# A change to a kernel

A Trainium2 kernel in Tile. Each change is traced through the code before it is run; then its result is given, and at the end why.

## The inputs

From the reference program:

~~~python
D_MODEL = 1024
BATCH = 1
SEQ = 512
DEPTH = 1
HEAD_DIM = 64
FOX_HEADS = 8
NSA_HEADS = 8
NSA_KV_HEADS = 2
CMP_BLOCK = 32
CMP_STRIDE = 16
CMP_HIDDEN = 256
SLC_BLOCK = 64
SLC_TOPK = 16
WINDOW = 512
Q_BLOCK = 128
N_GROUPS = 4
EXPERTS_PER_GROUP = 4
N_EXPERTS = N_GROUPS * EXPERTS_PER_GROUP
TOP_K_IN_GROUP = 2
D_EXPERT = 512
RMS_EPS = 1e-6
NEG_INF = -1e30
FORCE_SCORE = 1e4
FOX_W = FOX_HEADS * HEAD_DIM
NSA_W = NSA_HEADS * HEAD_DIM
NSA_KV_W = NSA_KV_HEADS * HEAD_DIM
IN_COLS = (FOX_W, FOX_W, FOX_W, FOX_HEADS,
           NSA_W, NSA_KV_W, NSA_KV_W, NSA_KV_W, NSA_KV_W, NSA_KV_W, NSA_KV_W, 3 * NSA_HEADS,
           D_MODEL, D_MODEL)
D_IN = sum(IN_COLS)
GRID_W = 64
EPS = 1e-6
NEG_INF_2 = -1e30
NA_HEADS = 8
NA_HEAD_DIM = 64
NA_WIN_H = 8
NA_WIN_W = 16
NA_QBLOCK_W = 16
NA_BAND_W = NA_QBLOCK_W + NA_WIN_W
NA_WIDTH = NA_HEADS * NA_HEAD_DIM
MLA_HEADS = 8
MLA_QK_NOPE = 64
MLA_QK_ROPE = 32
MLA_V_DIM = 64
MLA_Q_LORA = 256
MLA_KV_LORA = 128
MLA_QBLOCK = 128
def setup_inputs(seed=0):
    out = dict(first_inputs(seed))
    for name, value in second_inputs(seed + 1).items():
        if name != "x":
            out[name + "_2"] = value
    return out
def setup_inputs(seed=0):
    import zlib
    import numpy as np
    out = dict(_drawn_inputs(seed))
    spreads = {}
    factors = {'fox_q_g': 8.0,
     'fox_k_g': 4.316,
     'nsa_q_g': 8.0,
     'nsa_k_g': 7.517,
     'cmp_k_pos': 2.889,
     'b_group': 2.86,
     'b_router': 8.0,
     'mla_q_norm_g_2': 2.893,
     'ffn2_post_g_2': 3.368}
    for name, (base, spread) in spreads.items():
        noise = np.random.default_rng([zlib.crc32(name.encode()), seed]).standard_normal(out[name].shape)
        drawn = base * np.exp(spread * noise) if base else spread * noise
        out[name] = __import__('jax').numpy.asarray(drawn.astype(out[name].dtype))
    for name, factor in factors.items():
        out[name] = (out[name] * factor).astype(out[name].dtype)
    return out
~~~

## The kernel

This version passes the check below. Parts that the changes do not touch are left out, as marked.

~~~python
import math
from contextlib import ExitStack
import numpy as np
import concourse.bass as bass
import concourse.tile as tile
from concourse import mybir
from concourse._compat import with_exitstack
F32 = mybir.dt.float32
F32R = mybir.dt.float32r
BF = mybir.dt.bfloat16
I32 = mybir.dt.int32
AF = mybir.ActivationFunctionType
OP = mybir.AluOpType
PSUM = bass.MemoryType.PSUM
DRAM = bass.MemoryType.DRAM
AX = mybir.AxisListType
S, D, P = 512, 1024, 128
NT = S // P
KD = D // P
# ... lines 20 to 23 left out
NEXP, DEXP = 16, 512
# ... lines 25 to 29 left out
def first_then_second_block(ctx: ExitStack, tc: tile.TileContext, a: dict, out: bass.AP, stop=None):
    nc = tc.nc
    sb = ctx.enter_context(tc.tile_pool(name="sb", bufs=1))
# ... lines 33 to 40 left out
        return sb.tile(list(shape), dt, tag=tag or n, name=n, bufs=bufs)
    def unit(shape, dt=F32, name="u"):
        return T(shape, dt, tag="u", bufs=12, name=name)
    def w4(shape, dt=F32, name="w4"):
        return T(shape, dt, tag="w4", bufs=3, name=name)
# ... lines 46 to 69 left out
    def copy(o, i):
        flip[0] += 1
        if flip[0] % 2:
            nc.scalar.copy(o, i)
        else:
            nc.vector.tensor_copy(o, i)
# ... lines 76 to 78 left out
    def load(name, shape, src=None, q=None):
        t = T(shape, name=name)
        (q or nc.gpsimd).dma_start(t, a[name] if src is None else src)
        return t
    zero_b = T([P, 512], BF, name="zero_b")
    for tag, n, bufs in (("u", 2 * D, 12), ("gain", D, 1), ("raw", 2240, 4), ("w2", 512, 4), ("arena", 1280, 1),
                         ("w4", D, 3), ("whi", 2240, 2), ("wlo", 2240, 2)):
        T([P, n], F32R if tag in ("whi", "wlo") else F32, tag=tag, bufs=bufs, name="room")
# ... lines 87 to 92 left out
    def mm3(o, lh, ll, rh, rl, start, stop, skip=False):
        nc.tensor.matmul(o, lh, rh, start=start, stop=False, skip_group_check=skip)
        nc.tensor.matmul(o, ll, rh, start=False, stop=False, skip_group_check=skip)
        last_mm[0] = nc.tensor.matmul(o, lh, rl, start=False, stop=stop, skip_group_check=skip).ins
    def wraw(src, k, n, rows="(k p) n -> p k n", raw=None):
        raw = T([P, 2240], tag="raw", bufs=4) if raw is None else raw
        rv = raw[:, :k * n].rearrange("p (k n) -> p k n", k=k)
        nc.sync.dma_start(rv, src.rearrange(rows, p=P))
        return rv
    lo_eng = [nc.vector]
    def wsplit(rv, eng=None, room=None):
        k, n = rv.shape[1], rv.shape[2]
        hi, lo = room or [T([P, 2240], F32R, tag=t, bufs=2) for t in ("whi", "wlo")]
        hv = hi[:, :k * n].rearrange("p (k n) -> p k n", k=k)
        lv = lo[:, :k * n].rearrange("p (k n) -> p k n", k=k)
        h = max(1, k // 2)
        for k0 in range(0, k, h):
            sl = slice(k0, min(k, k0 + h))
            nc.scalar.copy(hv[:, sl], rv[:, sl])
            (eng or lo_eng[0]).tensor_sub(lv[:, sl], rv[:, sl], hv[:, sl])
        return hv, lv
    def wchunk(src, k, n):
        return wsplit(wraw(src, k, n))
    class Chunk:
        def __init__(self, src, k, n, room=None, rows="(k p) n -> p k n", parts=None):
            self.new_parts = parts
            self.src, self.k, self.n, self.room, self.raw, self.parts = src, k, n, room, None, None
            self.rows = rows
        def load(self, raw=None):
            if self.raw is None:
                self.raw = wraw(self.src(), self.k, self.n, self.rows, raw)
        def __call__(self, eng=None):
            if self.parts is None and self.room:
                self.parts = [r.rearrange("p (k n) -> p k n", k=self.k) for r in self.room]
                src = self.src().rearrange(self.rows, p=P)
                for k, n in ((k, n) for k in range(self.k) for n in range(0, self.n, 512)):
                    m = min(512, self.n - n)
                    raw, hv, lv = w2([P, m], name="wr"), *(w[:, k, n:n + m] for w in self.parts)
                    nc.sync.dma_start(raw, src[:, k, n:n + m])
                    nc.scalar.copy(hv, raw)
                    nc.vector.tensor_sub(lv, raw, hv)
            elif self.parts is None:
                self.load()
                self.parts = wsplit(self.raw, eng, self.new_parts and self.new_parts())
            return self.parts
    def newton(v, n):
        p = v.shape[0]
        nh = T([p, n], tag="rs_n", bufs=3)
        nc.vector.tensor_scalar(nh, v, -0.5, None, op0=OP.mult)
        y = T([p, n], tag="rs_y", bufs=3)
        t = T([p, n], tag="rs_t", bufs=3)
        nc.vector.tensor_scalar(y.bitcast(I32), v.bitcast(I32), -0.5, float(0x5F3759DF), op0=OP.mult, op1=OP.add)
# ... lines 145 to 155 left out
    def rsqrt(ssq, n, dim):
        v = T([ssq.shape[0], n], tag="rs_v", bufs=4)
        nc.vector.tensor_scalar(v, ssq, 1.0 / dim, EPS, op0=OP.mult, op1=OP.add)
        return newton(v, n)
    def gain(name, early=False):
        g = w4([P, D], name="gain") if early else T([P, D], tag="gain", name="gain")
        nc.gpsimd.dma_start(g, bcast(name, D))
        return g
    def sumsq(x, scratch, scale=1.0):
        s = T([P, 1], tag="ssq", bufs=12)
        nc.scalar.activation(scratch, x, AF.Square, scale=scale, accum_out=s)
# ... lines 167 to 173 left out
    def rms_tok(x, g, n=D, ahead=True):
# ... lines 175 to 180 left out
        h = w4([P, n], name="hn")
# ... lines 182 to 189 left out
    def rms_pair(xs, g):
# ... lines 191 to 193 left out
        for j, x in enumerate(xs):
            hs.append(w4([P, D], name="hn"))
            nc.vector.tensor_tensor(hs[j][:, halves[0]], x[:, halves[0]], g[:, halves[0]], op=OP.mult)
            for c, cs in enumerate(halves):
                sq = nc.scalar.activation(w2([P, 512], BF, name="sqj"), x[:, cs], AF.Square, scale=1.0 / 32,
                                          accum_out=ss[:, c, j:j + 1])
# ... lines 200 to 206 left out
        return hs, (sq.ins, mul.ins)
    def feature_major(src, i, dst, k0=0, tag="t"):
        n = src.shape[1] // P
        for h in range(0, n, 4):
# ... lines 211 to 214 left out
            hi, lo = dst[(k0 + h) // 4]
            ks = (k0 + h) % 4
            tv = t[:, :m * P].rearrange("p (k t) -> p k t", k=m)
            o = hi[:, ks:ks + m, i * P:(i + 1) * P]
            last = nc.scalar.copy(o, tv), nc.vector.tensor_sub(lo[:, ks:ks + m, i * P:(i + 1) * P], tv, o)
        return last
    def fm_tiles(n=2, name="fm"):
        return [(unit([P, 4, S], F32R, name + "h"), unit([P, 4, S], F32R, name + "l")) for _ in range(n)]
    class Norm:
        def __init__(self, g, name, ahead=True):
            self.g, self.name, self.ahead, self.z, self.t = g, name, ahead, None, {}
        def begin(self):
            self.g = gain(self.g, True)
        def prep(self, i, x):
            self.t[i] = rms_tok(x, self.g, ahead=self.ahead)
        def prep2(self, i, x):
            (self.t[i], self.t[i + 1]), ins = rms_pair([x[:, j] for j in range(2)], self.g)
            return ins
# ... lines 233 to 241 left out
    def fm_at(z, k, sl=slice(0, S)):
        return z[k // 4][0][:, k % 4, sl], z[k // 4][1][:, k % 4, sl]
# ... lines 244 to 249 left out
    def feat_mm(p, z, wh, wl, m, sl=slice(0, S)):
        for k in range(KD):
            h, l = fm_at(z, k, sl)
            mm3(p[:, sl], wh[:, k, m * P:(m + 1) * P], wl[:, k, m * P:(m + 1) * P], h, l, k == 0, k == KD - 1,
                sl.stop - sl.start < S)
# ... lines 255 to 274 left out
    nc.scalar.activation(early, zero_b[:, 0:1], AF.Square)
# ... lines 276 to 310 left out
    def work_areas():
        t = T([P, 2240], tag="raw", bufs=4, name="attn_a")
        u = T([P, 2240], tag="raw", bufs=4, name="attn_b")
# ... lines 314 to 320 left out
    class Quad:
        def __init__(self, areas):
            self.areas, self.p = areas, {}
        def softmax(self, e, x, s, w, in1, scale, gate=None):
            sp = self.areas[0].next()[:, :w]
            mn, sm, rc = (T([P, 1], tag=t, bufs=8) for t in ("mn", "sm", "rc1"))
            nc.vector.tensor_tensor_reduce(out=sp, in0=s[:, :w], in1=in1, scale=scale, scalar=BIG,
                                           op0=OP.add, op1=OP.min, accum_out=mn)
            nc.scalar.activation(sp, sp, AF.Exp, bias=mn, scale=-1.0, accum_out=sm)
            nc.vector.reciprocal(rc, sm)
            if gate is not None:
                nc.vector.tensor_tensor(rc, rc, gate, op=OP.mult)
            nc.gpsimd.tensor_tensor(sp, sp, rc.to_broadcast([P, w]), op=OP.mult)
# ... lines 334 to 349 left out
    def softmax(sp, s, w, in1, scale, sums):
        mn = T([P, 1], tag="mn", bufs=8)
        nc.vector.tensor_tensor_reduce(out=sp[:, :w], in0=s[:, :w], in1=in1, scale=scale, scalar=BIG,
                                       op0=OP.add, op1=OP.min, accum_out=mn)
        nc.scalar.activation(sp[:, :w], sp[:, :w], AF.Exp, bias=mn, scale=-1.0, accum_out=sums)
# ... lines 355 to 365 left out
    def raw_heads(nh, done, mul=None):
        raw = w4([P, NT, 256], name="qraw")
        sq = w4([P, NT, 256], name="qsq")
        n = nh * HD
        def ev(i, p):
            nc.scalar.copy(raw[:, i, :n], p[:, :n])
            nc.scalar.activation(sq[:, i, :n], p[:, :n], AF.Square)
# ... lines 373 to 376 left out
            nc.vector.tensor_reduce(ss, sq[:, i2, :n].rearrange("p i (h d) -> p i h d", h=nh), AX.X, OP.add)
            r = rsqrt(ss.rearrange("p i h -> p (i h)"), 2 * nh, HD)
            rv = r.rearrange("p (i h) -> p i h", i=2)
            if mul is not None:
                nc.vector.tensor_tensor(rv, rv, mul[:, None, :].to_broadcast([P, 2, nh]), op=OP.mult)
            done(i2, raw[:, i2, :n].rearrange("p i (h d) -> p i h d", h=nh),
                 rv[:, :, :, None].to_broadcast([P, 2, nh, HD]))
        return raw, sq, ev
# ... lines 385 to 392 left out
    nc.vector.tensor_tensor(zf, fg[:, :, 0:8], bf[:, None, :].to_broadcast([P, NT, 8]), op=OP.add)
    ab = T([P, NT, 8], name="ab")
    nc.scalar.activation(ab, zf, AF.Abs)
    nc.scalar.activation(ab, ab, AF.Exp, scale=-1.0)
    nc.scalar.activation(ab, ab, AF.Ln, bias=1.0)
    lf = T([P, NT, 8], name="lf")
    nc.vector.scalar_tensor_tensor(lf, zf, 0.0, ab, op0=OP.min, op1=OP.subtract)
# ... lines 400 to 417 left out
    def fox(g):
# ... lines 419 to 421 left out
        def scaled(i2, rw, rv):
            nc.vector.tensor_tensor(rw, rw, rv, op=OP.mult)
# ... lines 424 to 434 left out
        def doubled(i2, rw, rv):
            for e in range(2):
                nc.vector.tensor_tensor(dup[:, i2, :, e], rw, rv, op=OP.mult)
        tok_proj(C_FK + 256 * g, 256, raw_heads(4, doubled)[2])
        kT = [unit([P, 2, 2, S], F32R, name="fkT") for _ in range(2)]
        def post_k():
            for h in range(4):
# ... lines 442 to 446 left out
                nc.vector.scalar_tensor_tensor(u[:, 1], t, gf, u[:, 0].bitcast(F32), op0=OP.mult, op1=OP.subtract)
# ... lines 448 to 457 left out
        areas = Many(areas1[0].slots[:1] + areas1[0].slots[-1:] + [Slots(w4([P, D], name="attn_c"), 2)]), areas1[1]
        hi, lo = oT_f[0]
        for pr in range(2):
            o = bank("o")
            for i0 in (2, 0):
# ... lines 463 to 473 left out
                def finish(qd=qd, o=o, i0=i0, pr=pr):
# ... lines 475 to 478 left out
                    nc.scalar.copy(hi[:, 2 * g + pr, c], o[:, c])
                    nc.vector.tensor_sub(lo[:, 2 * g + pr, c], o[:, c], hi[:, 2 * g + pr, c])
# ... lines 481 to 498 left out
    kcT = w4([P, 2, S], name="kcT")
# ... lines 500 to 506 left out
    for g in range(2):
        hl = unit([P, NT, 4, 2, HD], F32R, name="nqhl")
        def scaled(i2, rw, rv, hl=hl):
            nc.vector.tensor_tensor(rw, rw, rv, op=OP.mult)
            nc.scalar.copy(hl[:, i2, :, 0], rw)
            nc.vector.tensor_sub(hl[:, i2, :, 1], rw, hl[:, i2, :, 0])
        raw, sq, ev = raw_heads(4, scaled, inv_slope[:, 4 * g:4 * g + 4])
# ... lines 514 to 525 left out
    for b, c, n in ((0, C_KS, 256), (1, C_KW, 280)):
        def doubled(i2, rw, rv):
            dup = sq[:, i2].rearrange("p i (g e d) -> p i g e d", g=2, e=2)
            for e in range(2):
                nc.vector.tensor_tensor(dup[:, :, :, e], rw, rv, op=OP.mult)
        raw, sq, ev0 = raw_heads(2, doubled)
# ... lines 532 to 538 left out
        def post(sq=sq, u=u):
            for g in range(2):
# ... lines 541 to 544 left out
                nc.vector.scalar_tensor_tensor(u[:, g, 1], t, gk_prod, u[:, g, 0].bitcast(F32), op0=OP.mult,
                                               op1=OP.subtract)
# ... lines 547 to 555 left out
    kc2 = w4([P, 2, 2, 224], F32R, name="kc2")
# ... lines 557 to 562 left out
    for m, nm in ((0, "k"), (1, "v")):
        posT = T([P, 16], tag="posT", bufs=2)
        nc.sync.dma_start(posT, a[f"cmp_{nm}_pos"])
        blk = w4([P, 16, 2, 32], name="blk")
        nc.gpsimd.memset(blk, 0.0)
        x2 = x2u[:, m]
        for g in range(2):
            nc.vector.tensor_tensor(blk[:, :, g, 0:31], bass.AP(tensor=x2.tensor, offset=x2.offset + g * S,
                                                               ap=[list(x2.ap[0]), [2, 16], [16, 31]]),
                                    posT[:, :, None].to_broadcast([P, 16, 31]), op=OP.add)
# ... lines 573 to 601 left out
        if m == 0:
# ... lines 603 to 609 left out
            nc.scalar.activation(kd[:, 0], ck, AF.Square, accum_out=cq)
# ... lines 611 to 619 left out
        else:
            gd = w2([P, 2, 2, 4, 32], name="gd")
            for ht in range(2):
                nc.vector.tensor_copy(gd[:, ht], gh[:, ht * 64:(ht + 1) * 64].rearrange("p (g n) -> p g n", g=2)
                                      [:, :, None, :].to_broadcast([P, 2, 4, 32]))
# ... lines 625 to 635 left out
    scT = w4([P, 2, S], name="scT")
# ... lines 637 to 643 left out
    for i in range(NT):
# ... lines 645 to 648 left out
        nc.vector.tensor_tensor(sc, s[:, :256].rearrange("p (h n) -> p h n", h=8),
                                cbias[:, i:i + 1, :].to_broadcast([P, 8, 32]), op=OP.add)
        mx = T([P, 8], tag="cmx", bufs=2)
        nc.vector.tensor_reduce(mx, sc, AX.X, OP.max)
        nc.vector.tensor_tensor(sc, sc, mx[:, :, None].to_broadcast([P, 8, 32]), op=OP.subtract)
        nc.vector.tensor_tensor(sc, sc, nslope[:, :, None].to_broadcast([P, 8, 32]), op=OP.mult)
        nc.scalar.activation(sc, sc, AF.Exp)
        sm = T([P, 8], tag="csm", bufs=2)
        nc.vector.tensor_reduce(sm, sc, AX.X, OP.add)
        rc = T([P, 8], tag="rc8", bufs=4)
        nc.vector.reciprocal(rc, sm)
# ... lines 660 to 670 left out
        for g in range(2):
            nc.vector.tensor_tensor(occ[:, i].rearrange("p (k g d) -> p g k d", k=4, g=2)[:, g],
                                    o[:, 256 * g:256 * (g + 1)].rearrange("p (k d) -> p k d", k=4),
                                    rc[:, 4 * g:4 * g + 4, None].to_broadcast([P, 4, HD]), op=OP.mult)
    areas1 = Many(areas1[0].slots[:1] + areas1[0].slots[-1:] + [Slots(w4([P, D], name="attn_c"), 2)]), areas1[1]
    hi, lo = oT_n[0]
    for i in reversed(range(NT)):
# ... lines 678 to 682 left out
        for b in range(2):
            for pr in range(2):
# ... lines 685 to 692 left out
                def finish(qd=qd, o=o, i=i, b=b, pr=pr, iq=iq):
                    qd.values(o, 256 * pr, [[vkv[:, b, j, e * HD:(e + 1) * HD] for j in range(i + 1)]
                                            for e in range(2)], False, b == 1)
                    if (b, pr) == (1, 1):
                        ov = o.rearrange("p (k t) -> p k t", k=4)
                        nc.scalar.copy(hi[:, :, iq], ov)
                        nc.vector.tensor_sub(lo[:, :, iq], ov, hi[:, :, iq])
# ... lines 700 to 708 left out
    def up_weights(w, jj):
# ... lines 710 to 712 left out
        raw = T([P, 2240], tag="raw", bufs=4)
        rv = raw[:, :1024].rearrange("p (k n) -> p k n", k=4)
        for e in range(2):
            nc.sync.dma_start(rv[64 * e:64 * (e + 1)], src.rearrange("(e k d) n -> e d k n", e=2, k=4)[e])
        return rv
    for jj in range(4):
        prod = {}
        for b, w, oT in ((0, "w_fox_up", oT_f), (1, "w_nsa_up", oT_n)):
            wh, wl = wsplit(up_weights(w, jj))
            hi, lo = oT[0]
            for m in range(2):
                p = bank("s" if m else "mm")
                for k in range(4):
                    mm3(p, wh[:, k, m * P:(m + 1) * P], wl[:, k, m * P:(m + 1) * P], hi[:, k], lo[:, k], k == 0, k == 3)
# ... lines 727 to 730 left out
        for m in range(2):
            j = 2 * jj + m
            hi, lo = mixT[j // 4]
            pa, pb = prod[0, m], prod[1, m]
            nc.vector.tensor_tensor(pa, pa, pb, op=OP.add)
            nc.scalar.activation(hi[:, j % 4], pa, AF.Copy, scale=0.5)
            nc.vector.scalar_tensor_tensor(lo[:, j % 4], pa, 0.5, hi[:, j % 4].bitcast(F32), op0=OP.mult,
                                           op1=OP.subtract)
# ... lines 739 to 754 left out
    A = arena("moe")
# ... lines 756 to 758 left out
    nc.vector.tensor_reduce(fold, ident.rearrange("p (a j) -> p j a", a=4), AX.X, OP.add)
# ... lines 760 to 763 left out
    nc.vector.tensor_tensor(wr, wr, g_T[:, :, None].to_broadcast([P, KD, 32]), op=OP.mult)
# ... lines 765 to 781 left out
    lgg, lge = A([NT, 4]), A([NT, 16])
    info, val = T([P, NT, 16, 5], BF, name="info"), A([NT, 16])
    nc.vector.tensor_copy(val, rowid[:, :, None].to_broadcast([P, NT, 16]))
    for c in range(2):
        nc.vector.tensor_copy(info[:, :, :, c], val)
        if c == 0:
            nc.vector.tensor_tensor(val, val, info[:, :, :, c], op=OP.subtract)
    g_ffn = gain("norm_ffn_g")
    xgs = []
    def route(i):
# ... lines 792 to 795 left out
        hi, lo = th[i // 2][:, i % 2], tl[i // 2][:, i % 2]
        tt = w4([P, KD, P], name="tt")
        for h in range(2):
            cs = slice(512 * h, 512 * (h + 1))
            nc.vector.tensor_tensor(xg[:, cs].rearrange("t (k p) -> t p k", k=4),
                                    x[:, cs].rearrange("t (p k) -> t p k", k=4),
                                    g_ffn[:, cs].rearrange("t (p k) -> t p k", k=4), op=OP.mult)
            p = bank("t")
            for k in range(4):
# ... lines 805 to 811 stand in the diff
            b = 32 * (k % 4)
            nc.tensor.matmul(p[b:b + 32, :P], wr[:, k], tt[:, k], start=k < 4, stop=k >= 4, skip_group_check=True)
        lt = w2([P, P], name="lt")
        nc.scalar.copy(lt, p[:, :P])
        p = bank("t")
        nc.tensor.matmul(p[:, :32], lt, fold, start=True, stop=True)
        for o, c in ((lge, slice(4, 20)), (lgg, slice(0, 4))):
            nc.vector.scalar_tensor_tensor(o[:, i], p[:, c], r, br[:, c], op0=OP.mult, op1=OP.add)
# ... lines 820 to 828 stand in the diff
    def expert_weights(sel, room=None, deep=True):
        rows = "(p k) n -> p k n"
        def more():
            return [unit([P, 2048], F32R, name="wx") for _ in range(2)]
        return ([Chunk(lambda w=w, q=q: sel(w)[512 * q:512 * (q + 1), :], 4, 512, room, rows,
                       more if q and deep else None) for w in ("w_gate", "w_up") for q in range(2)]
                + [Chunk(lambda r=r: sel("w_down").rearrange("(p q) n -> p q n", p=P)[:, 2 * r:2 * r + 2], 2, D, room,
                         "p k n -> p k n") for r in range(2)])
    def rt(shape):
        return A([NT] + shape)
    def argmax(v, mx, oh, ix):
        io = iota[:, None, 0:4].to_broadcast(list(v.shape))
        nc.vector.tensor_reduce(mx, v, AX.X, OP.max)
        nc.vector.tensor_tensor(oh, v, mx[:, :, None].to_broadcast(list(v.shape)), op=OP.is_lt)
        nc.vector.scalar_tensor_tensor(oh, oh, 8.0, io, op0=OP.mult, op1=OP.add)
        nc.vector.tensor_reduce(ix, oh, AX.X, OP.min)
        nc.vector.tensor_tensor(oh, io, ix[:, :, None].to_broadcast(list(v.shape)), op=OP.is_equal)
    gm, gi, oh_g = A([NT]), A([NT]), rt([4])
    mxs, oh_e = [A([NT * 4]) for _ in range(2)], [A([NT * 4, 4]) for _ in range(2)]
    ei, e2 = A([NT * 4]), A([NT * 4, 4])
    ehb = T([P, NT, 16], BF, name="ehb")
    pos = rt([16])
    def experts_of(ts):
        argmax(lgg[:, ts], gm[:, ts], oh_g[:, ts], gi[:, ts])
        es = slice(4 * ts.start, 4 * ts.stop)
        v = lge[:, ts].rearrange("p i (g e) -> p (i g) e", g=4)
        argmax(v, mxs[0][:, es], oh_e[0][:, es], ei[:, es])
        nc.vector.scalar_tensor_tensor(e2[:, es], oh_e[0][:, es], NEG, v, op0=OP.mult, op1=OP.add)
        argmax(e2[:, es], mxs[1][:, es], oh_e[1][:, es], ei[:, es])
        nc.vector.tensor_tensor(e2[:, es], oh_e[0][:, es], oh_e[1][:, es], op=OP.add)
        og = oh_g[:, ts].rearrange("p i g -> p (i g)")[:, :, None]
        return nc.vector.tensor_tensor(ehb[:, ts].rearrange("p i (g e) -> p (i g) e", g=4), e2[:, es],
                                       og.to_broadcast(list(e2[:, es].shape)), op=OP.mult).ins
# ... lines 862 to 870 left out
    def one_hots(oh, i, posx):
        for j in range(2):
            ins = nc.vector.tensor_scalar(oh[:, i, j * P:(j + 1) * P], iota[:, 1:], posx(i, j), None, op0=OP.is_equal)
        return ins.ins
    def gather_mm(p, k, oh, tiles=(3,)):
        for kk in range(2):
            cs = slice((k + kk) * P, (k + kk + 1) * P)
            for i in tiles:
                for src in (th, tl):
                    nc.tensor.matmul(p[:, kk * 256:(kk + 1) * 256], src[i // 2][:, i % 2, cs], oh[:, i],
                                     start=src is th and i == 0 and kk == 0, stop=src is tl and i == NT - 1,
                                     skip_group_check=True)
    def pos_0(i, j):
        return pos[:, i, j:j + 1]
    early, first_oh, last_route = slice(0, 3), [], []
    def route_all(i):
        if i == 3:
            experts_of(early)
        last_route.append(route(i))
        if i == 3:
            ranks(early)
            first_oh.append(w4([P, NT, 256], F32R, name="oh"))
            for t in range(3):
                one_hots(first_oh[0], t, pos_0)
    weights = [expert_weights(lambda w, e=e: a[w][e], None, e > 0) for e in range(NEXP)]
    proj_residual(a["w_out"], mixT, add_x, route_all)
    if stop == "x1":
        dump(x1)
        return
    for c in range(4):
# ... lines 901 to 908 stand in the diff
    last_t = slice(3, 4)
    experts_of(last_t)
    ranks(last_t)
    cp = bank("o")
    for i in range(NT):
        ins = nc.tensor.matmul(cp[:, :16], ones_b, ehb[:, i, :], start=i == 0, stop=i == NT - 1)
    with tc.issue_after(ins.ins):
        for k in (2, 3):
# ... lines 917 to 955 stand in the diff
            nc.scalar.copy(t[:, j // 2, 512 * (j % 2):512 * (j % 2 + 1)], zero_b)
    class Pair:
        def __init__(self, posx, infox, oh, xt=None):
            self.posx, self.infox, self.oh, self.xt = posx, infox, oh, xt
            self.xh, self.xl = None, None
        def select(self):
            for i in range(NT):
                one_hots(self.oh, i, self.posx)
        def rows(self):
            ohb = self.oh.bitcast(BF).rearrange("p i (s two) -> p i s two", two=2)
            self.ip = ip = bank("t")
            for j in range(2):
                for i in range(NT):
                    nc.tensor.matmul(ip[:, 5 * j:5 * j + 5], ohb[:, i, j * P:(j + 1) * P, 1], self.infox(i, j),
                                     start=i == 0, stop=i == NT - 1)
        def fetch(self):
            iv = self.ip[:, :10].rearrange("p (j c) -> p j c", j=2)
            sm = T([P, 2, 2], tag="msum", bufs=5)
            nc.vector.tensor_reduce(sm[:, :, 0], iv[:, :, 0:2], AX.X, OP.add)
            nc.vector.tensor_reduce(sm[:, :, 1], iv[:, :, 2:5], AX.X, OP.add)
            idx = T([P, 2], I32, tag="idx", bufs=5)
            nc.vector.tensor_scalar(idx, sm[:, :, 0], float(S), None, op0=OP.add)
            self.meta = [(idx[:, j:j + 1], sm[:, j, 1:2]) for j in range(2)]
            if self.xt is not None:
                for j in range(2):
                    nc.gpsimd.indirect_dma_start(
                        out=self.xt[:, j], out_offset=None, in_=xg_d,
                        in_offset=bass.IndirectOffsetOnAxis(ap=self.meta[j][0], axis=0), bounds_check=S - 1,
                        oob_is_err=False)
        def room(self):
            self.xh, self.xl = unit([P, KD, 256], F32R, name="xh"), unit([P, KD, 256], F32R, name="xl")
        def turn(self, j, h):
            if self.xh is None:
                self.room()
            t = bank("t")
            for k in range(4):
                nc.tensor.transpose(t[:, k * P:(k + 1) * P], self.xt[:, j, (4 * h + k) * P:(4 * h + k + 1) * P], ident)
            tv = t.rearrange("p (k t) -> p k t", k=4)
            o = slice(4 * h, 4 * h + 4), slice(j * P, (j + 1) * P)
            def split():
                nc.scalar.copy(self.xh[:, o[0], o[1]], tv)
# ... lines 997 to 1003 stand in the diff
        acc = []
        for q, tag in ((0, "mm"), (2, "s")):
            p = bank(tag)
            for c in range(2):
                wh, wl = ws[q + c]()
                if rest:
                    rest()
                for k in range(4):
                    mm3(p, xh[:, 4 * c + k, sl], xl[:, 4 * c + k, sl], wh[:, k], wl[:, k], c + k == 0, c == 1 and k == 3)
                rest = steps.pop(0)() if steps else None
            acc.append(p)
        sl, hd = w2([P, DEXP], name="sl"), w2([P, DEXP], name="hd")
# ... lines 1016 to 1022 stand in the diff
                nc.tensor.transpose(t[:, f * P:(f + 1) * P], hd[:, f * P:(f + 1) * P], ident)
            ht = w4([P, 2, 4, P], F32R, name="ht")
            tv = t.rearrange("p (f t) -> p f t", f=4)
            nc.scalar.copy(ht[:, 0], tv)
            nc.vector.tensor_sub(ht[:, 1], tv, ht[:, 0])
            return ht
        return turned
# ... lines 1030 to 1033 left out
    def expert_out(ht, ws, idx, room=unit, mid=lambda: None):
        ys = room([P, D], name="ys")
        ps2 = [bank("o") for _ in range(2)]
        for r in range(2):
            wh, wl = ws[4 + r]()
            while after and r == 0:
                (after.pop(0) or int)()
            for c in range(2):
                down(ps2[c], ht, r, c, wh, wl)
                if r == c == 0:
                    nxt = mid()
                if r:
                    nc.scalar.copy(ys[:, c * 512:(c + 1) * 512], ps2[c])
        nc.gpsimd.indirect_dma_start(out=y_d, out_offset=bass.IndirectOffsetOnAxis(ap=idx, axis=0),
                                     in_=ys, in_offset=None, bounds_check=S - 1, oob_is_err=False, compute_op=OP.add)
        return nxt
    def pair_of(e):
        oh = (w4([P, NT, 256], F32R, name="oh") if e == NEXP - 2
              else first_oh[0] if e == 0 else T([P, NT, 256], F32R, tag="gain", name="oh"))
        return Pair(lambda i, j: pos[:, i, e + j:e + j + 1], lambda i, j: info[:, i, e + j, :], oh,
                    fetched[e // 2 % 2] if e else None)
    pair = pair_of(0)
    pair.room()
    for k in range(0, KD, 2):
        p = pbanks[k // 2]
        gather_mm(p, k, first_oh[0])
# ... lines 1060 to 1067 stand in the diff
        with tc.For_i(0, 3 * NEXP // 2, 1) as it:
            eb = T([P, 3], tag="eb", bufs=2)
            nc.gpsimd.dma_start(eb, a["c_eb"][bass.ds(it, 1)].rearrange("o p c -> (o p) c"))
            tm = ov[0]
            px = ov[1]
            ix = ov[2]
            ixb = T([P, NT, 2, 5], BF, tag="selib")
            sel = ov[3]
            for j in range(2):
                nc.vector.tensor_scalar(sel[:, j], iota[:, 0:16], eb[:, j:j + 1], None, op0=OP.is_equal)
                sj = sel[:, j:j + 1].to_broadcast([P, NT, 16])
                nc.vector.tensor_tensor(tm, pos, sj, op=OP.mult)
                nc.vector.tensor_reduce(px[:, :, j], tm, AX.X, OP.add)
                for c in range(5):
                    nc.vector.tensor_tensor(tm, info[:, :, :, c], sj, op=OP.mult)
                    nc.vector.tensor_reduce(ix[:, :, j, c], tm, AX.X, OP.add)
            nc.vector.tensor_scalar(px, px, eb[:, 2:3], None, op0=OP.subtract)
            nc.vector.tensor_copy(ixb, ix)
            more = Pair(lambda i, j: px[:, i, j:j + 1], lambda i, j: ixb[:, i, j, :],
                        w4([P, NT, 256], F32R, name="oh"), fetched[0])
            more.select()
            more.rows()
            more.fetch()
            for j in range(2):
                for h in range(2):
                    more.turn(j, h)()
            e0 = (it % (NEXP // 2)) * 2
# ... lines 1095 to 1101 stand in the diff
    def fetch_steps(e):
        def begin():
            pairs[e] = pair_of(e)
            pairs[e].select()
        def rows():
            pairs[e].rows()
            return pairs[e].fetch
        return [begin, rows]
    for e in range(NEXP - 1):
        j, steps = e % 2, []
# ... lines 1112 to 1128 stand in the diff
    x2 = [unit([P, 2, D], name="x2") for _ in range(2)]
    for i in range(NT):
        nc.sync.dma_start(x2[i // 2][:, i % 2], y_d[i * P:(i + 1) * P, :])
    for c in range(2):
        f1_in[c].load()
    parts = []
    norm_1 = Norm(gain("ffn1_pre_g_2"), "f1z")
    for j, (ht, ws) in enumerate((before[:2], (last, weights[NEXP - 1]))):
        t = bank("t")
        for i in range(NT):
            nc.tensor.transpose(t[:, i * P:(i + 1) * P], pair.oh[:, i, j * P:(j + 1) * P].bitcast(F32), ident)
# ... lines 1140 to 1143 left out
        for r in range(2):
            wh, wl = ws[4 + r]()
# ... lines 1146 to 1151 left out
        parts += [(ohT, ysp[:, 0]), (ohT, ysp[:, 1])]
    def last_products(i):
        adds = []
        for c in range(2):
            cs = slice(512 * c, 512 * (c + 1))
            p = bank("mm" if c else "s")
            for n, (ohT, y) in enumerate(parts):
# ... lines 1159 to 1163 left out
        for add in last_products(i):
            add()
    square, product = norm_1.prep2(0, x2[0])
    with tc.issue_after(square):
        f1_in[0]()
    adds = [last_products(i) for i in (2, 3)]
    with tc.issue_after(product):
        for add in adds:
# ... lines 1172 to 1174 left out
    with tc.issue_after(done[1].ins):
        for add in adds:
            add[0]()
    with tc.issue_after(done[0].ins):
# ... lines 1179 to 1188 left out
    def half_done(f, g, cs, scale, src=None):
        src = f[:, cs] if src is None else src
# ... lines 1191 to 1193 left out
    def ffn(h, norm, win_, wdown, post, name, begin, done):
        part = [unit([P, 2, D], name=name + "p") for _ in range(2)]
        for fh, (t0, t1) in enumerate(((0, 3), (3, 7), (7, 11))):
            hid = []
            for t in range(t0, t1):
# ... lines 1199 to 1210 left out
                for c in range(2):
                    if t:
                        w = win_[2 * t + c]()
                    for m in range(2):
# ... lines 1215 to 1217 left out
                        if c == 0:
                            sl = w2([P, S], name="sl")
                            nc.scalar.activation(sl, p, AF.Silu)
                            acc.append(sl)
                        else:
                            sl = acc[m]
                            nc.vector.tensor_tensor(sl, p, sl, op=OP.mult)
                            nc.scalar.copy(hu[:, m, 0], sl)
                            nc.vector.tensor_sub(hu[:, m, 1], sl, hu[:, m, 0])
# ... lines 1227 to 1229 left out
            if fin:
                gp = gain(post)
                begin()
# ... lines 1233 to 1276 left out
    def mixer_begin():
        norm_2.begin()
        room = [T([P, 2240], F32R, tag="raw", bufs=4, name="wc")[:, :1664] for _ in range(2)]
        ch.append(Chunk(lambda: w_in2[:512, 1536:1952], 4, 416, room)())
# ... lines 1281 to 1284 left out
    lo_eng[0] = nc.vector
# ... lines 1286 to 1297 left out
    def rope(x, nh):
        u = w2([P, NT, nh, 32], name="ru")
        for c0, c1 in ((0, 16), (16, 0)):
            nc.vector.tensor_tensor(u[:, :, :, c0:c0 + 16], x[:, :, :, c1:c1 + 16],
                                    sin[:, :, None, c0:c0 + 16].to_broadcast([P, NT, nh, 16]), op=OP.mult)
        nc.vector.tensor_tensor(x, x, cos[:, :, None, :].to_broadcast([P, NT, nh, 32]), op=OP.mult)
        nc.vector.tensor_tensor(x, x, u, op=OP.add)
    cqT = T([P, 2240], F32R, tag="raw", bufs=4, name="cqT")[:, :2048].rearrange("p (k e t) -> p k e t", k=2, e=2)
    ckT = w4([P, 2, S], F32R, name="ckT")
    ch.append(wsplit(wraw(w_in2[512:, 1536:1952], 4, 416)))
    v_d = dr.tile([S, 512], F32, name="v_d")
    wv = [Chunk(lambda q=q: w_in2[:, 1024 + 256 * q:1024 + 256 * (q + 1)], KD, 256,
                None if q else [unit([P, 2048], F32R, name="wv") for _ in range(2)]) for q in range(2)]
    wv[0].parts = wsplit(wraw(wv[0].src(), KD, 256), None, wv[0].room)
    def na_values(q, i):
        p = tok_mm(z, i, *wv[q](), 256)
# ... lines 1314 to 1317 left out
    for i in range(NT):
# ... lines 1319 to 1328 left out
        parts = ((0, 256, gqn), (256, 128, gkn))
        sq = [sumsq(p[:, c0:c0 + n], hb[:, c0:c0 + n]) for c0, n, g in parts]
        rs = [rsqrt(q, 1, n) for q, (c0, n, g) in zip(sq, parts)]
        for r, (c0, n, g) in zip(rs, parts):
# ... lines 1333 to 1349 left out
    def mla_weights(q):
        raw = T([P, 2240], tag="raw", bufs=4)
        nc.sync.dma_start(raw[:, :768].rearrange("p (k n) -> p k n", k=2),
                          a["mla_w_uq_2"][:, 384 * q:384 * (q + 1)].rearrange("(k p) n -> p k n", p=P))
        nc.sync.dma_start(raw[:, 768:1280], a["mla_w_ukv_2"][:, 512 * q:512 * (q + 1)])
        parts = wsplit(raw[:, :1280].rearrange("p (k n) -> p k n", k=2))
        flat = [w.rearrange("p k n -> p (k n)") for w in parts]
# ... lines 1357 to 1359 left out
    def mla_prep(g, uq, uk):
        cq, ck = slice(192 * (g % 2), 192 * (g % 2 + 1)), slice(256 * (g % 2), 256 * (g % 2 + 1))
        zq = w4([P, NT, 2, 96], name="zq")
        kh = w4([P, NT, 2, 96], name="kh")
# ... lines 1364 to 1378 left out
        nc.vector.tensor_copy(kh[:, :, :, 64:96], krot[:, :, None, :].to_broadcast([P, NT, 2, 32]))
        def fm():
            qk = []
            for src, sc in ((zq, MS), (kh, 1.0)):
                u = unit([P, 2, 2, S], F32R, name="mqk")
                for h in range(2):
# ... lines 1385 to 1388 left out
                    nc.vector.scalar_tensor_tensor(u[:96, h, 1], t[:96], sc, u[:96, h, 0].bitcast(F32), op0=OP.mult,
                                                   op1=OP.subtract)
# ... lines 1391 to 1393 left out
    def mla_attend(g, qk, mid, mid2):
        for i0 in (0, 2):
            qd, rcs = Quad(slots2), []
            for x in range(2):
                sums = T([P, 2], tag="sums", bufs=8)
                q = slice((i0 + x) * P, (i0 + x + 1) * P)
                for e in range(2):
# ... lines 1401 to 1403 left out
                    nc.vector.tensor_reduce(nm, s, AX.X, OP.max, negate=True)
                    sp = slots2[0].next()
                    nc.scalar.activation(sp, s, AF.Exp, bias=nm, accum_out=sums[:, e:e + 1])
# ... lines 1407 to 1415 left out
            def back(o, rcs, i0):
                oc = w2([P, 256], name="oc")
                copy(oc, o[:, :256])
                def rest():
# ... lines 1420 to 1422 left out
                    for x in range(2):
                        rc = T([P, 2], tag="rc", bufs=4)
                        nc.vector.reciprocal(rc, rcs[x])
                        nc.vector.tensor_tensor(om[:, i0 + x, P * g:P * (g + 1)].rearrange("p (h d) -> p h d", h=2),
                                                t[:, x * P:(x + 1) * P].rearrange("p (h d) -> p h d", h=2),
                                                rc[:, :, None].to_broadcast([P, 2, HD]), op=OP.mult)
# ... lines 1429 to 1459 left out
    for c0, dst in ((512, kn), (0, qn)):
        for c in range(2):
            wh, wl = wchunk(w_in2[:, c0 + 256 * c:c0 + 256 * (c + 1)], KD, 256)
            u = unit([P, 2, 2, S], F32R, name="naT")
            for m in range(2):
# ... lines 1465 to 1468 left out
                else:
# ... lines 1470 to 1472 left out
                    for n in range(4):
                        nc.scalar.activation(ho[:, n], pv[:, n], AF.Copy, scale=0.125)
                        nc.vector.scalar_tensor_tensor(lo_[:, n], pv[:, n], 0.125, ho[:, n].bitcast(F32), op0=OP.mult,
                                                       op1=OP.subtract)
# ... lines 1477 to 1490 left out
    held, msum = {}, [[None, None] for _ in range(NT)]
# ... lines 1492 to 1496 left out
        held[i, c] = bank(tag)
# ... lines 1498 to 1500 left out
    def na_fm(n, x):
# ... lines 1502 to 1505 left out
        hv, lv = (u.rearrange("p k (r c) -> p k r c", r=8)[:, :, :, 16 * n:16 * n + 16] for u in oT_na[0])
        for k in range(4):
            nc.scalar.copy(hv[:, k], tv[:, k])
            nc.vector.tensor_sub(lv[:, k], tv[:, k], hv[:, k])
    na_p = Slots(areas2[0].t, 8)
    def na_block(n):
        o = bank("o")
        sums = T([P, 8], tag="sums8", bufs=2)
        def rest(oc):
# ... lines 1515 to 1518 left out
            nc.vector.reciprocal(rc, sums)
            ot = areas2[2].next()
            nc.vector.tensor_tensor(ot.rearrange("p (h d) -> p h d", h=8), t.rearrange("p (h d) -> p h d", h=8),
                                    rc[:, :, None].to_broadcast([P, 8, HD]), op=OP.mult)
            x = rms_tok(ot, gno, 512)
            late.append(lambda: na_fm(n, x))
        def finish(hv, probs):
            for j in range(2):
# ... lines 1527 to 1531 left out
                for k in range(4):
                    h, e = 4 * hv + k, k % 2
# ... lines 1534 to 1536 left out
            if hv:
# ... lines 1538 to 1540 left out
        for hv in range(2):
            nb = w4([P, 4, 256], name="nb")
# ... lines 1543 to 1600 left out
    lo_eng[0] = nc.vector
# ... lines 1602 to 1650 left out
    tiles = []
# ... lines 1652 to 1674 left out
~~~

## The check

Each version is built for the chip and then run in the instruction-level simulator with its race detector on. The run must end, and the outputs must be finite and agree with the reference within bounds. A version can fail by a data race, a semaphore race, a deadlock, NaN or inf, wrong values, a read of memory that it has not written, or a refusal by the build. The simulator fills memory that was never written with NaN and refuses most reads of bytes that still belong to an earlier tile. Tile gives a tile its slot at its first write; tiles of one tag take their slots in the order in which the code first writes them, while other ready work may be reordered; a deadlock over slots is found when the kernel is built. The race detector takes semaphore waits and drains, with what follows from them, as order. Queue order serves between TensorE's matmuls and transposes, except in the row-tile case below; on another engine it does not order a compute instruction's write after an earlier compute instruction's read, whatever the distance. It also counts as data races, when nothing orders them, two engines on one PSUM bank and 32-partition quadrant, reads included; two matmuls from different row tiles of one tiling mode into one bank and quadrant; and two Pool instructions in which different Q7 cores both read or both write the same 16 partitions, the cores being counted from each operand's start partition. A wait on an engine's compute instruction covers its earlier compute instructions. Most reads of SBUF or PSUM bytes last written under another tensor's name are refused, padding included.

## Change 1, to the kernel above

~~~diff
--- before.py
+++ after.py
@@ -805,7 +805,7 @@
                 nc.tensor.transpose(p[:, k * P:(k + 1) * P], x[:, (4 * h + k) * P:(4 * h + k + 1) * P], ident)
             copy(tt[:, 4 * h:4 * h + 4], p.rearrange("p (k t) -> p k t", k=4))
         ssq = T([P, 1], tag="ssq", bufs=12)
-        square = nc.scalar.activation(hi, x, AF.Square, accum_out=ssq)
+        nc.scalar.activation(hi, x, AF.Square, accum_out=ssq)
         r = rsqrt(ssq, 1, D)
         p = bank("o")
         for k in range(KD):
@@ -820,9 +820,6 @@
         nc.scalar.activation(xg, xg, AF.Copy, scale=r)
         nc.scalar.dma_start(xg_d[i * P:(i + 1) * P, :], xg)
         nc.scalar.copy(hi, xg)
-        if i == 3:
-            with tc.issue_after(square.ins):
-                weights[0][0]()
         for cs in (slice(0, 512), slice(512, D)) if i == 3 else (slice(0, D),):
             low = nc.vector.tensor_tensor(lo[:, cs], xg[:, cs], hi[:, cs].bitcast(F32), op=OP.subtract)
         return low.ins
@@ -901,8 +898,6 @@
         weights[0][c].load()
     for w in weights[0][4:] + weights[1][:2]:
         w.load(unit([P, 2048], name="rawx"))
-    with tc.issue_after(last_route[-1]):
-        weights[0][1]()
     pbanks = [bank(t) for t in ("mm", "mm", "s", "s")]
     for k in range(2):
         gather_mm(pbanks[k], 2 * k, first_oh[0], range(3))
@@ -917,39 +912,9 @@
             gather_mm(pbanks[k], 2 * k, first_oh[0], range(3))
     mci = T([P, 1], I32, name="mci")
     nc.vector.tensor_reduce(mci, cp[:, :16], AX.X, OP.max)
-    one_hots(first_oh[0], 3, pos_0)
-    def bc(x, n):
-        return x.to_broadcast([P, NT, n])
-    def spread(h, o):
-        og = oh_g.rearrange("p i g -> p (i g)")[:, :, None].to_broadcast([P, NT * 4, 4])
-        nc.vector.tensor_tensor(o.rearrange("p i (g e) -> p (i g) e", g=4), h, og, op=OP.mult)
-        return o
-    def chosen(mx):
-        t, o = rt([4]), rt([1])
-        nc.vector.tensor_tensor(t, mx.rearrange("p (i g) -> p i g", g=4), oh_g, op=OP.mult)
-        nc.vector.tensor_reduce(o, t, AX.X, OP.add)
-        return o
-    m1, m2 = chosen(mxs[0]), chosen(mxs[1])
-    gx = rt([4])
-    nc.vector.tensor_tensor(gx, lgg, bc(gm[:, :, None], 4), op=OP.subtract)
-    nc.scalar.activation(gx, gx, AF.Exp)
-    p2 = rt([1])
-    nc.vector.tensor_tensor(p2, m2, m1, op=OP.subtract)
-    nc.scalar.activation(p2, p2, AF.Exp)
-    den = rt([1])
-    nc.vector.tensor_reduce(den, gx, AX.X, OP.add)
-    w12 = rt([2])
-    nc.vector.scalar_tensor_tensor(den, p2, 1.0, den, op0=OP.add, op1=OP.mult)
-    nc.vector.reciprocal(w12[:, :, 0:1], den)
-    nc.vector.tensor_tensor(w12[:, :, 1:2], p2, w12[:, :, 0:1], op=OP.mult)
-    e1h, e2h = spread(oh_e[0], rt([16])), spread(oh_e[1], rt([16]))
-    nc.vector.tensor_tensor(val, e1h, bc(w12[:, :, 0:1], 16), op=OP.mult)
-    nc.vector.tensor_tensor(e2h, e2h, bc(w12[:, :, 1:2], 16), op=OP.mult)
-    nc.vector.tensor_tensor(val, val, e2h, op=OP.add)
-    for c in range(2, 5):
-        nc.vector.tensor_copy(info[:, :, :, c], val)
-        if c < 4:
-            nc.vector.tensor_tensor(val, val, info[:, :, :, c], op=OP.subtract)
+    hot = one_hots(first_oh[0], 3, pos_0)
+    with tc.issue_after(hot):
+        weights[0][0]()
     fetched = [unit([P, 2, D], name="xt") for _ in range(2)]
     for t in fetched:
         for j in range(4):
@@ -997,7 +962,7 @@
                 nc.vector.tensor_sub(self.xl[:, o[0], o[1]], tv, self.xh[:, o[0], o[1]])
             return split
     after = []
-    def hidden(x, j, ws, wv, steps=()):
+    def hidden(x, j, ws, steps=()):
         xh, xl = x.xh, x.xl
         steps, rest = list(steps), None
         sl = slice(j * P, (j + 1) * P)
@@ -1016,7 +981,7 @@
         after.append(rest)
         nc.scalar.activation(sl, acc[0], AF.Silu)
         nc.vector.scalar_tensor_tensor(hd.rearrange("t (k p) -> t p k", k=4), acc[1].rearrange("t (p k) -> t p k", k=4),
-                                       wv, sl.rearrange("t (p k) -> t p k", k=4), op0=OP.mult, op1=OP.mult)
+                                       x.meta[j][1], sl.rearrange("t (p k) -> t p k", k=4), op0=OP.mult, op1=OP.mult)
         def turned():
             t = bank("t")
             for f in range(4):
@@ -1060,8 +1025,39 @@
         pv = p.rearrange("p (k t) -> p k t", k=2)
         nc.scalar.copy(pair.xh[:, k:k + 2], pv)
         nc.vector.tensor_sub(pair.xl[:, k:k + 2], pv, pair.xh[:, k:k + 2])
-    pair.rows()
-    pair.fetch()
+    def bc(x, n):
+        return x.to_broadcast([P, NT, n])
+    def spread(h, o):
+        og = oh_g.rearrange("p i g -> p (i g)")[:, :, None].to_broadcast([P, NT * 4, 4])
+        nc.vector.tensor_tensor(o.rearrange("p i (g e) -> p (i g) e", g=4), h, og, op=OP.mult)
+        return o
+    def chosen(mx):
+        t, o = rt([4]), rt([1])
+        nc.vector.tensor_tensor(t, mx.rearrange("p (i g) -> p i g", g=4), oh_g, op=OP.mult)
+        nc.vector.tensor_reduce(o, t, AX.X, OP.add)
+        return o
+    m1, m2 = chosen(mxs[0]), chosen(mxs[1])
+    gx = rt([4])
+    nc.vector.tensor_tensor(gx, lgg, bc(gm[:, :, None], 4), op=OP.subtract)
+    nc.scalar.activation(gx, gx, AF.Exp)
+    p2 = rt([1])
+    nc.vector.tensor_tensor(p2, m2, m1, op=OP.subtract)
+    nc.scalar.activation(p2, p2, AF.Exp)
+    den = rt([1])
+    nc.vector.tensor_reduce(den, gx, AX.X, OP.add)
+    w12 = rt([2])
+    nc.vector.scalar_tensor_tensor(den, p2, 1.0, den, op0=OP.add, op1=OP.mult)
+    nc.vector.reciprocal(w12[:, :, 0:1], den)
+    nc.vector.tensor_tensor(w12[:, :, 1:2], p2, w12[:, :, 0:1], op=OP.mult)
+    e1h, e2h = spread(oh_e[0], rt([16])), spread(oh_e[1], rt([16]))
+    nc.vector.tensor_tensor(val, e1h, bc(w12[:, :, 0:1], 16), op=OP.mult)
+    nc.vector.tensor_tensor(e2h, e2h, bc(w12[:, :, 1:2], 16), op=OP.mult)
+    nc.vector.tensor_tensor(val, val, e2h, op=OP.add)
+    for c in range(2, 5):
+        nc.vector.tensor_copy(info[:, :, :, c], val)
+        if c < 4:
+            nc.vector.tensor_tensor(val, val, info[:, :, :, c], op=OP.subtract)
+    weights[0][1]()
     ov = A([NT, 16]), A([NT, 2]), A([NT, 2, 5]), A([2, 16])
     most = nc.values_load(mci[0:1, 0:1], min_val=0, max_val=S)
     with tc.If(most > P):
@@ -1095,7 +1091,7 @@
             room = [unit([P, 2048], F32R, name="room") for _ in range(2)]
             for j in range(2):
                 ws = expert_weights(lambda w, j=j: a[w][bass.ds(e0 + j, 1)].rearrange("o k n -> (o k) n"), room, False)
-                expert_out(hidden(more, j, ws, more.meta[j][1])(), ws, more.meta[j][0], w4)
+                expert_out(hidden(more, j, ws)(), ws, more.meta[j][0], w4)
     for w in weights[1][2:4]:
         w.load(unit([P, 2048], name="rawx"))
     before, pairs = None, {0: pair}
@@ -1112,17 +1108,18 @@
         pair = pairs[e - j]
         if e == 0:
             steps = fetch_steps(2) + fetch_steps(4)
+            steps[0] = lambda begin=steps[0]: (pair.rows(), begin(), pair.fetch)[2]
         elif j:
             steps = [lambda q=q: pairs[e + 1].turn(q // 2, q % 2) for q in range(4)]
         elif e + 4 < NEXP:
             steps = fetch_steps(e + 4)
-        turned = hidden(pair, j, weights[e], pair.meta[j][1], steps)
+        turned = hidden(pair, j, weights[e], steps)
         ht = expert_out(*before, mid=turned) if before else turned()
         before = (ht, weights[e], pair.meta[j][0])
     def ffn_in(wgu):
         return [Chunk(lambda c=c: wgu[:, c:c + 256], KD, 256) for t in range(11) for c in (256 * t, FF + 256 * t)]
     f1_in = ffn_in(a["ffn1_w_gu_2"])
-    last = hidden(pair, 1, weights[NEXP - 1], pair.meta[1][1])()
+    last = hidden(pair, 1, weights[NEXP - 1])()
     for ws in weights[-2:]:
         for c in range(2):
             ws[4 + c].load()
~~~

### Trace

1. Hunks in order.
 - `route`: `square` is no longer kept; the `i == 3` block calling `weights[0][0]()` goes (tags `raw`, `whi`, `wlo`).
 - After the loads, `weights[0][1]()` under `issue_after(last_route[-1])` goes.
 - `hot = one_hots(...)`, then `weights[0][0]()` behind it. The routing-weight block (`bc` to the `info` columns 2 to 4) leaves this place.
 - `hidden` loses `wv` and reads `x.meta[j][1]`.
 - `pair.rows()` and `pair.fetch()` go before the `If`; the routing-weight block and `weights[0][1]()` stand there instead.
 - Callers of `hidden` drop an argument; `steps[0]` at e = 0 is wrapped so that it also issues `pair.rows()` and returns `pair.fetch`.

2. Does `weights[0][0]` still have its raw data? `weights[0][c].load()` for c = 0..3 takes four `raw` tiles, the tag's four slots. Before, chunk 0 was loaded inside `route(3)`, so the total was the same four. Each `load` is guarded by `if self.raw is None`, so the later call only splits. Nothing printed between these loads and the splits asks for a fifth `raw`: chunks 4, 5 and `weights[1][:2]` pass a `unit` tile instead. `raw` closes.

3. `whi`/`wlo`, two slots each. `expert_weights(..., None, e > 0)` gives `deep=False` for e = 0, so its chunks use these tags. Chunk 0 takes one pair, chunk 1 the other, and both stay live to `hidden(e=0)`. Between them nothing printed uses the tags; inside the runtime loop every chunk has `room` and goes through `w2`. Chunk 2 at e = 0 waits for chunk 0's matmuls, which precede it. No cycle.

4. The edge to `hot`. `one_hots` returns `ins.ins`, the second `tensor_scalar` on VectorE. Per the block's use, only VectorE instructions get an edge: the `tensor_sub` into `lo`. Could `hot` depend on those subs? It reads `iota` and `pos` and writes `first_oh[0]`; none comes from `weights[0]`. The ScalarE copies into `hi` have no edge, and the subs wait on them through data. Acyclic.

5. The moved block. Its `A(...)` and `rt(...)` requests keep their order: `chosen`, `gx`, `p2`, `den`, `w12`, `spread`, then `ov`. `mci`, `fetched` and the `xh`/`xl` copies are not shown taking arena space, so the arena total is unchanged. `val` and `info` columns 0 and 1 were written before `route`; columns 2 to 4 are now written just before the `If`. Does anything read them earlier? `gather_mm` reads `th`, `tl` and `oh`, not `info`. The loop reads `info[:, :, :, c]` for c up to 4, after the block. `bc` is shown used only within the block. Closed by program order plus Tile's dependency tracking.

6. The wrapper at e = 0. `lambda begin=steps[0]: (pair.rows(), begin(), pair.fetch)[2]` binds the old `begin` as default before the assignment. `pair` is resolved at call time; the call comes inside `hidden` at e = 0, where `pair = pairs[0]`. The trips:
 - q=0, c=0: matmuls, then pair 0 rows, pair 2 select; rest = pair 0 fetch.
 - q=0, c=1: `rest()` runs pair 0 fetch and sets `meta`; rest = pair 2 fetch after its rows.
 - q=2, c=0: `rest()` fetches pair 2; step 3 selects pair 4, rest None.
 - q=2, c=1: pair 4 rows; its fetch goes to `after`.
 
 `x.meta[0][1]` is read after that loop, so `meta` exists. `before = (ht, weights[e], pair.meta[j][0])` comes later still. Pair 0 has `xt` None, so its fetch starts no DMA.

7. Other `meta` readers. e = 1 uses pair 0's. e = 2 uses pair 2's, set at q=2, c=0. In the overflow loop `more.fetch()` precedes `hidden(more, j, ws)`. For e = 15, `pair` is pair 14 and was fetched earlier. `msum` and `idx` have five slots and the number of live pairs has not risen.

8. PSUM tag `t` at e = 0. The old order had pair 0's `ip` before the `If`. Now `ip` is written in step 0 and last read by the two `tensor_reduce` of pair 0's fetch, issued before pair 2's `bank("t")`. So one bank is requested and released before the next; `bank` itself is left out, but there is no new overlap between `t` tiles here. The groups in `rows` each finish before the next column group starts, so the `has_written` clearing over a bank, which the Trainium skill's PSUM page describes, does not cut a sum.

9. The lifetime of `first_oh[0]` is the real change. It is a `w4` tile, three slots, and its last read moves from before the `If` to e = 0, after it. Does the loop starve? One slot is held across the branch, two remain. Loop requests in first-write order: `oh`, `ht`, `ys`, `ht`, `ys`.
 - `oh` takes slot A; its last reader is `more.rows()`.
 - `ht` (j=0) takes slot B.
 - `ys` (j=0) is first written at r=1, c=0 while `ht` is still needed for c=1; it takes A, since `oh` is done. Two live, which fits.
 - `ht` (j=1) takes B after the last `down` matmul of j=0.
 - `ys` (j=1) takes A once the accumulating DMA of j=0 has read it.
 
 No request waits on something after the loop.

10. That rests on slots coming from whichever is free, not by strict rotation: under rotation the first `ys` would land on `first_oh`'s slot. Pair 14's `oh` is `w4` and made at e = 10, read again by the transposes near the end, while `ht` is taken at e = 10 to 15; rotation over three slots could not serve that. Two successive `ht` tiles plus that `oh` make exactly three live, so free-slot allocation is what the code relies on.

11. After the loop: pair 0's rows read `first_oh[0]` in `hidden(e=0)` before `ht` of e = 0 is written. Pair 2's `oh` is on tag `gain`, one slot, whose earlier holder `g_ffn` ended in `route(3)`; pair 4's `oh` comes after pair 2's rows. No hold-and-wait.

12. `unit`, twelve slots: `weights[0][4:]` 2, `weights[1][:2]` 2, `fetched` 2, `xh`/`xl` 2, and `th`/`tl` up to their gathers. No unit request was added or moved relative to the others.

13. Operands. `x.meta[j][1]` is `sm[:, j, 1:2]`, [P, 1] F32 in SBUF, the same operand `wv` was. `info` is bf16 against the bf16 view of `oh`, as before. DMA, Pool and bank pairings are unaltered, and arithmetic order per value is the same.

14. Weighing. The riskiest new access is the late read of `first_oh[0]` by `pair.rows()` across the branch and loop; it closes since the loop needs at most two `w4` tiles at once and `oh`'s last use is `more.rows()`. The second is `x.meta` inside `hidden`, closed by `rest()` at q=0, c=1. A remaining uncertainty is a hidden `w4` user in the omitted lines. The forecast is that the version passes.

Verdict before the run: it passes the check (chance of passing: 88 in 100).

### Result

The version deadlocked.

~~~text
DeadlockException: Deadlock detected!
Tile mixer_1990_11529 (needed by I-11531, InstDMACopy from kernel.py::1289) is waiting for a slot of tag 'arena' of pool 'sb' (bufs=1); all of that tag's slots are held by moe_959_4852.
Tile whi_1158_6299 (needed by I-6301, InstTensorCopy from kernel.py::111) is waiting for a slot of tag 'whi' of pool 'sb' (bufs=2); all of that tag's slots are held by whi_1061_5668, whi_1067_5732.
Tile oh_1162_6328 (needed by I-6329, InstTensorScalarPtr from kernel.py::870) is waiting for a slot of tag 'gain' of pool 'sb' (bufs=1); all of that tag's slots are held by oh_1153_6263.
Tile oh_1071_5796 (needed by I-5752, BassTileConditionalBlock from kernel.py::1063) is waiting for a slot of tag 'w4' of pool 'sb' (bufs=3); only 1 of that tag's slots is held (by oh_1045_5560), but this control-flow block can't start until as many are free as its body uses.
Tile raw_1209_6607 (needed by I-6608, InstDMACopy from kernel.py::100) is waiting for a slot of tag 'raw' of pool 'sb' (bufs=4); all of that tag's slots are held by raw_1048_5571, raw_1049_5573, raw_1200_6548, raw_1204_6577.
If the tiles on a line above must be live at the same time, raise bufs= for their tag or give some of them another tag.
  line 1668, in kernel: with tile.TileContext(nc) as tc:
~~~

## Trying a fix

The message's `w4` line names `oh_1045_5560`, the only `w4` tile held, and the conditional block `I-5752`, which cannot start until as many slots are free as its body uses. That tile is `first_oh[0]`. The change moves its last reader, `pair.rows()`, from before `tc.If(most > P)` into `steps[0]` at e = 0, after the block. The body makes `oh`, `ht` and `ys`, so two free slots of three do not suffice: the block waits for the release, and the release stands behind the block. The `whi`, `raw`, `gain` and `arena` lines are waits behind it. A repair can keep `first_oh[0]` off `w4` while leaving the late rows. Tag `gain` has the size (4 × 256 = D words), is absent from the body, and `g_ffn` is last read in `route(3)`.

~~~diff
--- before.py
+++ after.py
@@ -887,5 +887,5 @@
         if i == 3:
             ranks(early)
-            first_oh.append(w4([P, NT, 256], F32R, name="oh"))
+            first_oh.append(T([P, NT, 256], F32R, tag="gain", name="oh"))
             for t in range(3):
                 one_hots(first_oh[0], t, pos_0)
~~~

No `w4` tile then stays live across the branch. The `gain` slot passes from `g_ffn`, after its product in `route(3)`, to `first_oh[0]`, and then to pair 2's `oh`; the wrapped step issues `pair.rows()` before `begin()`, so that handover has no cycle. The tag has one slot, so a `gain` user in the left-out lines between could deadlock, but none is printed. A fault hidden behind the deadlock could still show; passing is likely. Chance of passing: 87 in 100.

The patched version passed the check.

The run confirms that moving `first_oh[0]` to `gain` cures the deadlock for the check; the patched version was not run on a chip. The late `pair.rows()` stays. Two waits are new: `first_oh[0]` waits for the last read of `g_ffn`, and pair 2's `oh` for pair 0's rows. Another `gain` user in the left-out lines could deadlock, for example if pair 0's rows, or something that they wait for, waited on it; the run shows that none does. Keeping the tile off `w4` is not the only repair: issuing `pair.rows()` and `pair.fetch()` before the `If`, after the moved routing block, would also free the `w4` slot, at the cost of that deferral.

## Why change 1 failed

The deciding rule comes from the message: a control-flow block cannot start until as many slots of a tag are free as its body uses. Five `w4` requests in the body, though few are live at once, left no slot to spare. Before the change, `pair.rows()` stood ahead of the `If`, so the tile's last read did not depend on the block.

On a chip. The build stops while the instructions are being ordered, so no program exists and nothing reaches a chip.

The trace in hindsight. Step 9 found the right tile, tag and branch and then closed it wrongly. "One slot is held across the branch, two remain" is true, but "Two live, which fits" does not follow: two free slots were too few for the block to start. It replayed the loop slot by slot and did not ask whether the block could start. Its closing line, "No request waits on something after the loop", is false as well: the block's entry waits on `pair.rows()`, which stands after it. Five `w4` requests against `bufs=3`, with a slot held by a tile whose last reader stands after the block, was the warning in the printed code.

Step 11's "No hold-and-wait" looked at the code after the loop and did not ask whether the block could start. Step 10's free-slot argument may hold, but does not bear on the block's entry. Step 14 repeated "at most two `w4` tiles" as the closing reason.

To carry over. When a tile is written before a control-flow block, not used in it, and last read after it by work that cannot be reordered ahead of the block, count that tile's slot as taken at the block's entry, and check that the slots left cover all the slots of the tag that the body uses (here all three, for five requests), not only its peak of live tiles.
